# A change to a kernel

A Trainium2 kernel in raw Bass. Each change is traced through the code before it is run; then its result is given, and at the end why.

## The inputs

From the reference program:

~~~python
D_MODEL = 1024
BATCH = 1
SEQ = 1024
DEPTH = 2
DEC_BATCH = 8
DEC_SEQ = 4
PAST_LEN = 256
PAGE_SIZE = 128
N_MIXERS = 2
N_CONV_LAYERS = (DEPTH + 1) // 2
N_ATTN_LAYERS = DEPTH // 2
N_HEADS = 16
HEAD_DIM = D_MODEL // N_HEADS
CONV_WIDTH = 3
D_FF = 2816
Q_BLOCK = 128
NORM_EPS = 1e-6
SB_BIAS_MEAN = -6.0
kernel_name = "hybrid_shortconv_stickbreaking_convffn_step"
_drawn_inputs = setup_inputs
def setup_inputs(seed: int = 0) -> dict:
    key = jax.random.key(seed)
    ks = jax.random.split(key, 24)
    n_pages = PAST_LEN // PAGE_SIZE
    n_used = DEC_BATCH * n_pages
    n_pool = (5 * n_used + 3) // 4
    nrm = jax.random.normal
    f32 = jnp.float32
    d, w = D_MODEL, CONV_WIDTH
    perm = jax.random.permutation(ks[0], n_pool)[:n_used]
    page_table = perm.reshape(DEC_BATCH, n_pages).astype(jnp.int32)
    return {
        "x_prompt": nrm(ks[1], (BATCH, SEQ, d), f32),
        "x_sample": nrm(ks[2], (DEC_BATCH, DEC_SEQ, d), f32),
        "cache_k": nrm(ks[3], (N_ATTN_LAYERS, n_pool, PAGE_SIZE, N_HEADS, HEAD_DIM), f32),
        "cache_v": nrm(ks[4], (N_ATTN_LAYERS, n_pool, PAGE_SIZE, N_HEADS, HEAD_DIM), f32),
        "state_conv": nrm(ks[5], (N_CONV_LAYERS, DEC_BATCH, w - 1, d), f32),
        "state_ffn": nrm(ks[6], (DEPTH, DEC_BATCH, w - 1, D_FF), f32),
        "page_table": page_table,
        "norm_mix": 1.0 + 0.02 * nrm(ks[7], (DEPTH, d), f32),
        "norm_ffn": 1.0 + 0.02 * nrm(ks[8], (DEPTH, d), f32),
        "norm_final": 1.0 + 0.02 * nrm(ks[9], (d,), f32),
        "w_sc_in": nrm(ks[10], (N_CONV_LAYERS, d, 3 * d), f32) * d ** -0.5,
        "w_sc_dw": nrm(ks[11], (N_CONV_LAYERS, w, d), f32) * w ** -0.5,
        "w_sc_out": nrm(ks[12], (N_CONV_LAYERS, d, d), f32) * d ** -0.5,
        "w_qkv": nrm(ks[13], (N_ATTN_LAYERS, d, 3 * d), f32) * d ** -0.5,
        "w_o": nrm(ks[14], (N_ATTN_LAYERS, d, d), f32) * d ** -0.5,
        "sb_bias": SB_BIAS_MEAN + 0.5 * nrm(ks[19], (N_ATTN_LAYERS, N_HEADS), f32),
        "w_ffn_up": nrm(ks[15], (DEPTH, d, 2 * D_FF), f32) * d ** -0.5,
        "w_ffn_dw": nrm(ks[16], (DEPTH, w, D_FF), f32) * w ** -0.5,
        "b_ffn_dw": 0.01 * nrm(ks[17], (DEPTH, D_FF), f32),
        "w_ffn_down": nrm(ks[18], (DEPTH, D_FF, d), f32) * D_FF ** -0.5,
    }
def setup_inputs(seed=0):
    import zlib
    import numpy as np
    out = dict(_drawn_inputs(seed))
    spreads = {}
    factors = {'norm_final': 8.123,
     'sb_bias': 29.728,
     'b_ffn_dw': 8.0,
     'cache_k': 8.0,
     'cache_v': 8.0,
     'w_o': 8.0}
    for name, (base, spread) in spreads.items():
        noise = np.random.default_rng([zlib.crc32(name.encode()), seed]).standard_normal(out[name].shape)
        drawn = base * np.exp(spread * noise) if base else spread * noise
        out[name] = __import__('jax').numpy.asarray(drawn.astype(out[name].dtype))
    for name, factor in factors.items():
        out[name] = (out[name] * factor).astype(out[name].dtype)
    return out
~~~

## The kernel

This version passes the check below. Parts that the changes do not touch are left out, as marked.

~~~python
import concourse.bass as bass
from concourse import mybir
from contextlib import ExitStack
P = 128
D = 1024
KC = D // P
SEQ = 1024
NB, NT = 8, 4
NS = NB * NT
T = SEQ + NS
TJ = 3
TW = T // TJ
# ... lines 13 to 15 left out
H, DH = 16, 64
PAGES, PG = 2, 128
PAST = PAGES * PG
EPS = 1e-6
MASKED = -1e30
N_SC_IN, N_SC_OUT, N_FFN, N_QKV, N_WO = 3 * KC, KC, 3 * FC, 3 * KC, KC
# ... lines 22 to 24 left out
T_QKV = T_FFN0 + N_FFN
# ... lines 26 to 28 left out
RAW, SPLIT = 2, 3
# ... lines 30 to 34 left out
FULL = {}
FREE = {}
def _count():
    full, free = [0, 0], [0, 0]
    def phase(name, full0, full1, free0=None, free1=None):
        FULL[name] = tuple(full)
        FREE[name] = tuple(free)
        full[0] += full0
        full[1] += full1
        free[0] += full0 if free0 is None else free0
        free[1] += full1 if free1 is None else free1
    phase("norm0", 1, 0)
    phase("sc_in", N_SC_IN // 2, N_SC_IN // 2)
    phase("sc_out", KC // 2, KC // 2)
# ... lines 49 to 55 stand in the diff
    phase("norm4", 1, 0)
_count()
# ... lines 58 to 77 stand in the diff
    f32, f32r, bf16, i32 = mybir.dt.float32, mybir.dt.float32r, mybir.dt.bfloat16, mybir.dt.int32
    ACT, ALU = mybir.ActivationFunctionType, mybir.AluOpType
    ds = bass.ds
    ctx = ExitStack()
    with ctx:
        base = -(-nc.sbuf_base // 64) * 64
        arena = nc.sbuf_usable_end - base
        arena -= arena % 64
        ctx.enter_context(nc.sbuf_tensor("arena", [P, arena // 4], f32))
        top = [base]
        def at(offset, name, shape, dt):
            return nc.alloc_sbuf_tensor_at(name, shape, dt, offset=offset)
        def size(shape, dt):
            n = 1
            for d in shape[1:]:
                n *= d
            return -(-n * (2 if dt == bf16 else 4) // 32) * 32
        def sb(name, shape, dt=f32):
            t = at(top[0], name, shape, dt)
            top[0] += size(shape, dt)
            assert top[0] <= base + arena, name
            return t
        x = sb("x", [P, KC, T])
        h_at = top[0]
        h_hi = sb("h_hi", [P, KC, T], f32r)
        h_lo = sb("h_lo", [P, KC, T], f32r)
# ... lines 104 to 108 left out
        ident = sb("ident", [P, P])
        ident_b = sb("ident_b", [P, P], bf16)
        diag_b = sb("diag_b", [P, P], bf16)
# ... lines 112 to 117 left out
        new_sc = sb("new_sc", [P, KC, (1 + NB) * (CW - 1)])
        bias_h = sb("bias_h", [P, 2, H])
# ... lines 120 to 126 stand in the diff
        mixed = sb("mixed", [P, KC, T])
        after_mixed = top[0]
        ext = [sb(f"ext{n}", [P, T + CW - 1]) for n in range(2)]
        smp = [sb(f"smp{n}", [P, NB, CW - 1 + NT]) for n in range(2)]
        y = [sb(f"y{n}", [P, T]) for n in range(2)]
        square = [sb(f"square{n}", [P, T]) for n in range(2)]
        total = sb("total", [P, T])
        c_gate = [sb(f"c_gate{n}", [P, T]) for n in range(2)]
        new_ffn = sb("new_ffn", [P, FC, (1 + NB) * (CW - 1)])
        rstd2 = total
        top[0] = overlay
# ... lines 138 to 163 stand in the diff
        keep_s = [sb(f"keep_s{n}", [P, PAST + NS]) for n in range(2)]
# ... lines 165 to 178 stand in the diff
        w_high = sem("w_high")
        w_split = sem("w_split")
        w_used = sem("w_used")
        full = [sem("full0"), sem("full1")]
        taken = [sem("taken0"), sem("taken1")]
# ... lines 184 to 188 left out
        s_o_rows = sem("s_o_rows")
        s_o_turned = sem("s_o_turned")
        y_gained = sem("y_gained")
        y_by_pool = sem("y_by_pool")
        root_made = sem("root_made")
# ... lines 194 to 206 stand in the diff
        h_ready = sem("h_ready")
        smp_full = sem("smp_full")
        tapped = sem("tapped")
        convolved = sem("convolved")
# ... lines 211 to 217 stand in the diff
        beta_done = sem("beta_done")
        keep_done = sem("keep_done")
# ... lines 220 to 227 stand in the diff
        page_ids = sem("page_ids")
        s_set = sem("s_set")
# ... lines 230 to 242 left out
        block = ctx.enter_context(nc.Block())
        @block.sync
        def _(sp):
# ... lines 246 to 258 left out
            sp.dma_start(tap_ffn[:, :, :], taps_ffn).then_inc(consts, 16)
            sp.dma_start(ident[:, :], ident_in).then_inc(consts, 16)
            sp.dma_start(ident_b[:, :], ident_b_in).then_inc(consts, 16)
            sp.dma_start(diag_b[:, :], mask_diag).then_inc(consts, 16)
            for n in range(2, UNROLL):
                load_tile(n, n % RAW)
            sp.dma_start(new_b[:, :, :], mask_new).then_inc(consts, 16)
            sp.dma_start(bias_h[:, 0, :], bias_heads).then_inc(consts, 16)
            sp.dma_start(bias_r[:, 0:1], bias_rows).then_inc(consts, 16)
            sp.dma_start(st_ffn[:, :, :, :], state_ffn).then_inc(state_loaded, 16)
            early = T_WO + SPLIT + 1
            assert early % UNROLL == 0
            with sp.Fori(1, early // UNROLL) as i:
# ... lines 272 to 278 stand in the diff
                        return sp.value_load(page_row[0:1, ds(i * 8 + n * PAGES + g, 1)],
                                             min_val=0, max_val=cache_k.shape[0] - 1)
                    ids = [page(n, g) for n in (2 * pair, 2 * pair + 1) for g in range(PAGES)]
                    sp.wait_ge(s_scored, i * 2 + (pair + 1))
                    for n in (2 * pair, 2 * pair + 1):
                        for g in range(PAGES):
                            sp.dma_start(page_k[n][:, :, g, :],
                                         cache_k[ds(ids[n % 2 * PAGES + g], 1), :, :, :].rearrange("o p c t -> p (o c) t")).then_inc(page_k_in[n], 16)
                    sp.wait_ge(s_full, i * 2 + (pair + 1))
                    for n in (2 * pair, 2 * pair + 1):
                        for g in range(PAGES):
                            sp.dma_start(page_v[n][:, g, :],
                                         cache_v[ds(ids[n % 2 * PAGES + g], 1), :, :].rearrange("o p n -> p (o n)")).then_inc(page_v_in[n], 16)
# ... lines 292 to 298 left out
        def _(pool):
# ... lines 300 to 313 left out
            for j in range(TJ):
                block = slice(j * TW, (j + 1) * TW)
# ... lines 316 to 322 left out
        def _(pe):
            def three(o, w, c0, hi, lo, first, last, counts=False):
                mm = nc.tensor.matmul(o, w_hi[w][:, c0:c0 + P], hi, start=first, stop=False)
                if counts:
                    mm.then_inc(w_used, 1)
                nc.tensor.matmul(o, w_hi[w][:, c0:c0 + P], lo, start=False, stop=False)
                return nc.tensor.matmul(o, w_lo[w][:, c0:c0 + P], hi, start=False, stop=last)
            def norm_sum(name, nth):
                pe.wait_ge(summed, KC * (nth + 1))
                pe.wait_ge(taken[0], FREE[name][0] + 1)
                for j in range(TJ):
                    mm = nc.tensor.matmul(out[0][:, j, 0:TW], mean[:, :], total[:, j * TW:(j + 1) * TW],
                                          start=True, stop=True)
                mm.then_inc(full[0], 1)
            def linear(tile, ring, s, fill, h_base=None, midway=None):
                pe.wait_ge(w_split, tile + (RAW + 1))
                pe.wait_ge(taken[s], fill + 1)
                for k in range(KC):
                    if h_base is not None:
                        pe.wait_ge(h_ready, h_base + k + 1)
                    for j in range(TJ):
                        mm = three(out[s][:, j, 0:TW], ring, k * P, h_hi[:, k, j * TW:(j + 1) * TW],
                                   h_lo[:, k, j * TW:(j + 1) * TW], k == 0, k == KC - 1,
                                   k == j == 0)
                    if k == 2 and midway is not None:
                        midway()
                mm.then_inc(full[s], 1)
# ... lines 350 to 361 left out
            def down(tile, ring0, k0, name, trip, slot, group, early_release):
# ... lines 363 to 366 left out
                for f, kk in order:
# ... lines 368 to 373 left out
                    for j in range(TJ):
                        mm = three(out[s][:, j, 0:TW], (ring0 + kk) % SPLIT, f * P,
# ... lines 376 to 394 left out
            def sc_in(trip, first):
                for n in range(6):
                    s = (n + 1) % 2
                    linear(trip * 6 + n, n % SPLIT, s, trip * 3 + (FREE["sc_in"][s] + n // 2),
                           H_SC_IN if first and n == 0 else None)
                    if first and n == 0:
                        norm_sum("norm0", 0)
            sc_in(0, True)
            with pe.Fori(1, KC // 2) as i:
# ... lines 404 to 477 stand in the diff
            def sample_scores(bp):
                pe.wait_ge(s_set, bp + 1)
                bank_s = out[1][:, bp % 2, :]
                for b in range(2):
                    slot, rows = 2 * (bp % 2) + b, slice(64 * b, 64 * b + 64)
# ... lines 483 to 499 left out
            def sample_values(bp):
# ... lines 501 to 506 left out
                for b in range(2):
                    slot, rows = 2 * (bp % 2) + b, slice(64 * b, 64 * b + 64)
                    pe.wait_ge(page_v_in[slot], (bp // 2 + 1) * 32)
                    for half in range(2):
                        for g in range(PAGES):
                            mm = nc.tensor.matmul(out[0][rows, half, :], w_ts[:, g, rows],
# ... lines 513 to 515 left out
            def sample_out(bp):
                pe.wait_ge(s_o_rows, bp + 1)
                pe.wait_ge(s_out, bp + 1)
                for c in range(KC):
                    mm = nc.tensor.transpose(score[1][:, c * P:(c + 1) * P], o_rows[:, c * P:(c + 1) * P], ident[:, :])
# ... lines 521 to 536 left out
        def _(act):
            def act_op(o, i, func=ACT.Copy, **kw):
                return nc.scalar.activation(o, i, func, **kw)
# ... lines 540 to 647 left out
            with act.Fori(0, KC // 2) as i:
                for n in range(2):
# ... lines 650 to 656 left out
                    act.wait_ge(taken[s], i * 3 + (FREE["sc_in"][s] + (k + 1) // 2 + 2))
# ... lines 658 to 661 left out
            act.wait_ge(full[0], FULL["sc_out"][0])
            act.wait_ge(taken[1], FREE["sc_out"][1] + 1)
            split_mixed(lambda: act.wait_ge(taken[0], FREE["sc_out"][0] + 1))
            norm(1, "sc_out", 0, False)
            act.preload_act_table(ACT.Silu)
            ffn(0)
            norm(2, "ffn0", FFN_OUT - KC, False)
# ... lines 669 to 721 stand in the diff
                act_op(beta_s[bp % 2][:, :], z, ACT.Sigmoid, bias=bias_r[:, 0:1]).then_inc(s_beta, 1)
# ... lines 723 to 729 stand in the diff
                    sample_sigmoids(bp + 1)
                sample_rows(bp)
# ... lines 732 to 737 left out
            for j in range(TJ):
                act.wait_ge(y_made, Y_BY_DVE * (j + 1))
                act.wait_ge(y_by_pool, (KC - Y_BY_DVE) * (j + 1))
# ... lines 741 to 747 stand in the diff
            for s in range(2):
# ... lines 749 to 755 stand in the diff
            V.memset(mean[:, :], 1.0 / D).then_inc(made, 1)
            V.memset(eps[:, :], EPS).then_inc(made, 1)
            for n in range(2):
                V.memset(ext[n][:, 0:CW - 1], 0.0).then_inc(made, 1)
            def wide(t):
                return t.rearrange("p (a b) -> p a b", a=TJ)
            def norm(nth, add, h_first):
                def low(f):
                    dve.wait_ge(h_high, H_BASE[nth] + f + 1)
                    V.scalar_tensor_tensor(h_lo[:, f, :], x[:, f, :], gain[:, nth, f:f + 1],
                                           h_hi[:, f, :].bitcast(f32), ALU.mult, ALU.subtract).then_inc(h_ready, 1)
# ... lines 767 to 806 left out
            def conv(m, par, tap):
# ... lines 808 to 812 left out
                for n in range(1, CW):
# ... lines 814 to 820 left out
                    last = V.scalar_tensor_tensor(r, q[:, :, n:n + NT], tap(n), r, ALU.mult, ALU.add)
# ... lines 822 to 870 left out
            with dve.Fori(0, KC // 2) as i:
                for n in range(2):
# ... lines 873 to 884 left out
                    dve.wait_ge(taken[s], i * 3 + (FREE["sc_in"][s] + k // 2 + 2))
# ... lines 886 to 889 left out
                    V.tensor_tensor(y[n][:, :], y[n][:, :], rstd[:, :], ALU.mult).then_inc(y_scaled, 1)
                    dve.wait_ge(y_scaled, m + 1)
                    dve.wait_ge(full[s], i * 3 + (FULL["sc_in"][s] + k // 2 + 1))
                    V.tensor_tensor(mixed[:, ds(m, 1), :].rearrange("p o (a b) -> p (o a) b", a=TJ),
                                    y[n][:, :].rearrange("p (a b) -> p a b", a=TJ), result(s),
                                    ALU.mult).then_inc(taken[s], 1)
            split_mixed(H_SC_OUT)
# ... lines 897 to 945 stand in the diff
            def sample_q(bp):
                if bp >= 2:
                    dve.wait_ge(s_scored, bp + 1)
                for h in range(2):
                    rows = slice(DH * h, DH * h + DH)
# ... lines 951 to 955 left out
            def sample_weigh(bp):
# ... lines 957 to 960 left out
                n, w, back = PAST + NS, beta_s[bp % 2], keep_s[bp % 2][:, PAST + NS - 1:0:-1]
# ... lines 962 to 968 left out
            def sample_take(bp):
                dve.wait_ge(s_o_turned, bp + 1)
                for h in range(2):
                    rows = slice(DH * h, DH * h + DH)
# ... lines 973 to 990 left out
            sample_take(NB // 2 - 1)
            for n in range(2):
# ... lines 993 to 998 stand in the diff
            for j in range(TJ):
                block = slice(j * TW, (j + 1) * TW)
                dve.wait_ge(root_made, j + 1)
                V.reciprocal(rstd[:, block], total[:, block]).then_inc(rstd_made, 1)
                dve.wait_ge(rstd_made, 4 + j + 1)
                for f in range(Y_BY_DVE):
                    if j == 0:
                        dve.wait_ge(y_gained, f + 1)
                    V.tensor_tensor(y_rows[:, f, block], y_rows[:, f, block], rstd[:, block], ALU.mult).then_inc(y_made, 1)
def kernel(**inputs):
# ... lines 1009 to 1013 left out
    def by_features(v):
        v = v.reshape(v.shape[:-1] + (v.shape[-1] // P, P))
        return np.moveaxis(np.moveaxis(v, -1, 0), -1, 1)
    def tiles(w, order):
        k, n = w.shape
        t = w.reshape(k // P, P, n // P, P).transpose(2, 1, 0, 3).reshape(n // P, P, k)
        return t[order]
# ... lines 1021 to 1027 stand in the diff
        down = a["w_ffn_down"][layer].reshape(FC, P, D)
        rows = [up[0:4]]
        for g in range(1, PAIRS):
            rows += [up[4 * g:4 * g + 4], down[2 * g - 2:2 * g]]
        return rows + [down[FC - 2:]]
# ... lines 1033 to 1045 left out
    arrays = {
# ... lines 1047 to 1054 left out
        "bias_rows": np.tile(np.repeat(a["sb_bias"].reshape(H), NT), 2).reshape(P, 1),
# ... lines 1056 to 1076 left out
    k_p, k_s = by_tokens(got["k_out"])
    v_p, v_s = by_tokens(got["v_out"])
# ... lines 1079 to 1088 left out
~~~

## The check

Each version is built for the chip and then run in the instruction-level simulator with its race detector on. The run must end, and the outputs must be finite and agree with the reference within bounds. A version can fail by a data race, a semaphore race, a deadlock, NaN or inf, wrong values, a read of memory that it has not written, or a refusal by the build. The simulator fills memory that was never written with NaN and refuses most reads of bytes that still belong to an earlier tile.

## Change 1, to the kernel above

~~~diff
--- before.py
+++ after.py
@@ -49,7 +49,7 @@
     phase("norm1", 1, 0)
     phase("ffn0", FFN_OUT // 2, FFN_OUT // 2)
     phase("norm2", 1, 0)
-    phase("qkv", 2 * KC, KC, 3 * KC, 2 * KC)
+    phase("qkv", 0, 0)
     phase("wo", KC // 2, KC // 2)
     phase("norm3", 1, 0)
     phase("ffn1", FFN_OUT // 2, FFN_OUT // 2)
@@ -58,20 +58,34 @@
 M_SC, M_FFN = 0, (KC, KC + FC)
 H_SC_IN, H_SC_OUT, H_FFN0, H_QKV, H_WO, H_FFN1 = (KC * n for n in range(6))
 QT = SEQ // P
-TILE_ORDER = [QT - 1 - n for n in range(QT)]
-STEPS = [(i, h) for i in TILE_ORDER for h in range(2)]
-UNITS = [(j, first, min(4, i + 1 - first)) for j, (i, h) in enumerate(STEPS) for first in range(0, i + 1, 4)]
-BY_ACT = [STEPS[j][0] >= 4 and first == 0 for j, first, n in UNITS]
-N_STEPS, N_UNITS = len(STEPS), len(UNITS)
-W_T = 4
-AHEAD = W_T - 1
+STEPS = QT
+TILE = [QT - 1 - s for s in range(STEPS)]
+WIDTH = [P * (i + 1) for i in TILE]
+WIDE = [i >= 4 for i in TILE]
+N_WIDE = sum(WIDE)
+CHUNKS = 3 * TJ
+PER_HEAD = 2 * STEPS
+PER_TURN = 2 * (STEPS + N_WIDE)
+PER_SECOND = 2 * N_WIDE
+PER_VALUES = STEPS + N_WIDE
+TURN_0, VALUES_0, FIRST_0, OUT_0 = 4, 5, 1, 1
+def blocks(s, u):
+    return range(4 * u, min(4 * u + 4, TILE[s] + 1))
+def turns(s, u, h):
+    if s < 0:
+        return turns(s + STEPS, u, h) - PER_TURN
+    return 2 * (s + sum(WIDE[:s])) + 2 * u + h + 1
+def values_done(s, u):
+    if s < 0:
+        return values_done(s + STEPS, u) - PER_VALUES
+    return s + 1 + sum(WIDE[:s + u])
+def second_done(s):
+    return 2 * sum(WIDE[:s + 1])
+def pair_count(pair, more=None):
+    if more is None:
+        return lambda per, n: pair * per + n
+    return lambda per, n: pair * (2 * per) + (more * per + n)
 Y_BY_DVE = 5
-def copied(u):
-    return BY_ACT[u], sum(a == BY_ACT[u] for a in BY_ACT[:u + 1])
-def first_unit(j):
-    return min(u for u in range(N_UNITS) if UNITS[u][0] == j)
-def turned_by(j):
-    return 1 + max(u for u in range(N_UNITS) if UNITS[u][0] == j)
 def build(nc, x_in, weights, taps_sc, taps_ffn, state_sc, state_ffn, gains, bias_heads, bias_rows,
           cache_k, cache_v, pages, mask_diag, mask_new, ident_in, ident_b_in,
           y_out, k_out, v_out, conv_out, ffn_out):
@@ -120,7 +134,7 @@
         bias_r = sb("bias_r", [P, 2])
         eps = sb("eps", [P, 1])
         bias_now = [sb(f"bias_now{n}", [P, 1]) for n in range(2)]
-        bias_pair = sb("bias_pair", [P, 2, 2])
+        bias_pair = [sb(f"bias_pair{n}", [P, 2, 2]) for n in range(2)]
         page_row = sb("page_row", [1, NB * PAGES], i32)
         rstd = sb("rstd", [P, T])
         overlay = top[0]
@@ -138,26 +152,27 @@
         a_hi = sb("a_hi", [P, 2, 2, T], f32r)
         a_lo = sb("a_lo", [P, 2, 2, T], f32r)
         assert top[0] == after_mixed
-        q_t = sb("q_t", [P, T])
-        k_t = sb("k_t", [P, T])
-        v_t = sb("v_t", [P, T])
-        v_rows = sb("v_rows", [P, QT, P])
         q_s = sb("q_s", [P, KC, NS])
         k_s = sb("k_s", [P, KC, NS])
         v_s = sb("v_s", [P, KC, NS])
         after_s = top[0]
-        beta = [sb(f"beta{n}", [P, SEQ]) for n in range(2)]
-        keep = [sb(f"keep{n}", [P, SEQ]) for n in range(2)]
+        q_t = [sb(f"q_t{n}", [P, T]) for n in range(2)]
+        k_t = [sb(f"k_t{n}", [P, T]) for n in range(2)]
+        v_t = sb("v_t", [P, T])
+        v_rows = sb("v_rows", [P, QT, P])
+        w_second = [sb(f"w_second{h}", [P, 4, P]) for h in range(2)]
+        top[0] = base
+        beta = [[sb(f"beta{n}{h}", [P, SEQ]) for h in range(2)] for n in range(2)]
+        keep = [sb(f"keep{h}", [P, SEQ]) for h in range(2)]
         prod = sb("prod", [P, SEQ])
-        w_t = [sb(f"w_t{n}", [P, 4, P]) for n in range(W_T)]
+        w_first = [sb(f"w_first{h}", [P, 4, P]) for h in range(2)]
+        assert top[0] <= h_at
         top[0] = h_at
         page_k = [sb(f"page_k{n}", [P, KC, PAGES, PG]) for n in range(4)]
         page_v = [sb(f"page_v{n}", [P, PAGES, D]) for n in range(4)]
         assert top[0] <= h_end
-        top[0] = after_mixed
+        top[0] = after_s
         q_rows = [sb(f"q_rows{n}", [P, KC * (P + 2 * NT)]) for n in range(2)]
-        assert top[0] <= after_s - 3 * size(q_s.shape, f32)
-        top[0] = after_s
         v_new = sb("v_new", [NS, D])
         o_rows = sb("o_rows", [P, D])
         beta_s = [sb(f"beta_s{n}", [P, PAST + NS]) for n in range(2)]
@@ -165,14 +180,18 @@
         prod_s = sb("prod_s", [P, PAST + NS])
         w_ts = sb("w_ts", [P, PAGES + 1, P])
         y_rows = at(h_at, "y_rows", [P, KC, T], f32)
+        x_spill = nc.dram_tensor("x_spill", (KC, P, T), f32, kind="Internal").ap()
         bank = [ctx.enter_context(nc.psum_tensor(f"bank{n}", [P, 3 if n < 2 else 2, 512], f32)) for n in range(3)]
         out = [bank[0], bank[1]]
         spare = bank[2]
         def result(s):
             return out[s][:, :, 0:TW]
         score = [out[1][:, 0:2, :].rearrange("p a b -> p (a b)"), spare[:, :, :].rearrange("p a b -> p (a b)")]
-        turned = [out[1][:, 2, :], out[0][:, 2, :]]
-        attended = out[0][:, 0:2, :].rearrange("p a b -> p (a b)")
+        def projected(n):
+            return out[0][:, n, 0:TW]
+        turned = [out[0][:, 2, :], out[1][:, 2, :]]
+        attended = out[0][:, 1, :]
+        o_s = out[0][:, 0:2, :].rearrange("p a b -> p (a b)")
         def sem(name):
             return ctx.enter_context(nc.semaphore(name))
         raw_loaded = [sem(f"raw_loaded{n}") for n in range(RAW)]
@@ -194,13 +213,21 @@
         consts = sem("consts")
         state_loaded = sem("state_loaded")
         made = sem("made")
-        kv_free = sem("kv_free")
+        x_spilled = sem("x_spilled")
+        x_back = sem("x_back")
+        lin_full = sem("lin_full")
+        lin_taken = sem("lin_taken")
+        q_copied = sem("q_copied")
+        k_copied = sem("k_copied")
+        v_copied = sem("v_copied")
+        k_stored = sem("k_stored")
+        v_stored = sem("v_stored")
+        att_out = sem("att_out")
         negated = sem("negated")
         rstd_made = sem("rstd_made")
         bias_set = sem("bias_set")
         pair_bias_set = sem("pair_bias_set")
         split_begun = sem("split_begun")
-        new_copied = sem("new_copied")
         squared = sem("squared")
         summed = sem("summed")
         h_high = sem("h_high")
@@ -211,7 +238,6 @@
         silued = sem("silued")
         a_high = sem("a_high")
         a_ready = sem("a_ready")
-        kv_stored = sem("kv_stored")
         v_turned = sem("v_turned")
         v_ready = sem("v_ready")
         scored = sem("scored")
@@ -220,8 +246,8 @@
         scanned = sem("scanned")
         weighed = sem("weighed")
         turn_done = sem("turn_done")
-        w_t_by_act = sem("w_t_by_act")
-        w_t_by_dve = sem("w_t_by_dve")
+        first_copied = sem("first_copied")
+        second_copied = sem("second_copied")
         pv_done = sem("pv_done")
         page_k_in = [sem(f"page_k_in{n}") for n in range(4)]
         page_v_in = [sem(f"page_v_in{n}") for n in range(4)]
@@ -272,7 +298,7 @@
                 for u in range(UNROLL):
                     load_tile(i * UNROLL + u, u % RAW)
             sp.wait_ge(page_ids, 16)
-            sp.wait_ge(taken[0], FREE["qkv"][0] + 3 * (KC - 1) + 2 + 1)
+            sp.wait_ge(lin_taken, CHUNKS * KC)
             with sp.Fori(0, 2) as i:
                 for pair in range(2):
                     def page(n, g):
@@ -404,74 +430,115 @@
                 sc_in(i, False)
             tiles_of("sc_out", T_SC_OUT, H_SC_OUT)
             ffn(0)
-            def scores(pair, j):
-                i, h = STEPS[j]
-                rows = slice(DH * h, DH * h + DH)
-                pe.wait_ge(keep_done, pair * N_STEPS + (j + 1))
-                width = P * (i + 1)
+            def scores(count, s, par):
+                i, width = TILE[s], WIDTH[s]
+                pe.wait_ge(keep_done, count(PER_HEAD, 2 * s + 2))
                 for n0 in range(0, width, 512):
                     n1 = min(n0 + 512, width)
-                    nc.tensor.matmul(score[j % 2][:, n0:n1], q_t[rows, i * P:(i + 1) * P], k_t[rows, n0:n1],
-                                     start=True, stop=n1 < width)
-                nc.tensor.matmul(score[j % 2][:, width - P:width], ident_b[:, :], diag_b[:, :],
-                                 start=False, stop=True).then_inc(scored, 1)
-            def unit_copied(pair, u):
-                by_act, n = copied(u)
-                if by_act:
-                    pe.wait_ge(w_t_by_act, pair * sum(BY_ACT) + n)
+                    for h in range(2):
+                        rows = slice(DH * h, DH * h + DH)
+                        nc.tensor.matmul(score[h][:, n0:n1], q_t[par][rows, i * P:(i + 1) * P],
+                                         k_t[par][rows, n0:n1], start=True, stop=n1 < width)
+                for h in range(2):
+                    nc.tensor.matmul(score[h][:, width - P:width], ident_b[:, :], diag_b[:, :],
+                                     start=False, stop=True).then_inc(scored, 1)
+            def project(count, n, bank_n, half=None, h_base=None):
+                w, j = n // TJ, n % TJ
+                ring = (T_QKV + w) % SPLIT
+                for k in range(KC) if half is None else range(half * KC // 2, (half + 1) * KC // 2):
+                    if k == 0 and j == 0:
+                        pe.wait_ge(w_split, count(3, T_QKV + w + (RAW + 1)))
+                    if h_base is not None:
+                        pe.wait_ge(h_ready, h_base + k + 1)
+                    mm = three(projected(bank_n), ring, k * P, h_hi[:, k, j * TW:(j + 1) * TW],
+                               h_lo[:, k, j * TW:(j + 1) * TW], k == 0, k == KC - 1, j == k == 0)
+                    if k == KC - 1:
+                        mm.then_inc(lin_full, 1)
+            def turn(count, s, u):
+                for h in range(2):
+                    if u == 0:
+                        pe.wait_ge(weighed, count(PER_HEAD, 2 * s + h + 2))
+                    if u == 1:
+                        pe.wait_ge(first_copied, count(PER_HEAD, 2 * s + h + 1 + FIRST_0))
+                    elif s == 0:
+                        pe.wait_ge(v_ready, count(2, 2))
+                    elif WIDE[s - 1]:
+                        pe.wait_ge(second_copied, count(PER_SECOND, second_done(s - 1) - 1 + h))
+                    else:
+                        pe.wait_ge(first_copied, count(PER_HEAD, 2 * (s - 1) + h + 1 + FIRST_0))
+                    for b in blocks(s, u):
+                        mm = nc.tensor.transpose(turned[h][:, (b - 4 * u) * P:(b - 4 * u + 1) * P],
+                                                 beta[s % 2][h][:, b * P:(b + 1) * P], ident[:, :])
+                    mm.then_inc(turn_done, 1)
+            def turn_v(count):
+                pe.wait_ge(lin_taken, count(CHUNKS, CHUNKS))
+                pe.wait_ge(first_copied, count(PER_HEAD, FIRST_0))
+                for b in range(QT):
+                    mm = nc.tensor.transpose(turned[b // 4][:, b % 4 * P:(b % 4 + 1) * P],
+                                             v_t[:, b * P:(b + 1) * P], ident[:, :])
+                mm.then_inc(v_turned, 1)
+            def values(count, s, u):
+                i = TILE[s]
+                if u == 0:
+                    pe.wait_ge(first_copied, count(PER_HEAD, 2 * s + 2 + FIRST_0))
+                    if s == 0:
+                        pe.wait_ge(att_out, count(2, OUT_0))
+                    elif s == 4:
+                        pe.wait_ge(att_out, count(2, 1 + OUT_0))
                 else:
-                    pe.wait_ge(w_t_by_dve, pair * (N_UNITS - sum(BY_ACT)) + n)
-            def turn(pair, u):
-                j, first, n = UNITS[u]
-                pe.wait_ge(weighed, pair * N_STEPS + (j + 2))
-                if u >= 2:
-                    unit_copied(pair, u - 2)
-                for b in range(n):
-                    mm = nc.tensor.transpose(turned[u % 2][:, b * P:(b + 1) * P],
-                                             beta[j % 2][:, (first + b) * P:(first + b + 1) * P], ident[:, :])
-                mm.then_inc(turn_done, 1)
-            def values(pair, u):
-                j, first, n = UNITS[u]
-                i, h = STEPS[j]
-                unit_copied(pair, u)
-                for b in range(n):
-                    mm = nc.tensor.matmul(attended[DH * h:DH * h + DH, i * P:(i + 1) * P],
-                                          v_rows[:, first + b, DH * h:DH * h + DH], w_t[u % W_T][:, b, :],
-                                          start=first + b == 0, stop=first + b == i)
+                    pe.wait_ge(second_copied, count(PER_SECOND, second_done(s)))
+                w = (w_first, w_second)[u]
+                for b in blocks(s, u):
+                    for h in range(2):
+                        cols = slice(DH * h, DH * h + DH)
+                        mm = nc.tensor.matmul(attended[cols, i % 4 * P:(i % 4 + 1) * P], v_rows[:, b, cols],
+                                              w[h][:, b - 4 * u, :], start=b == 0, stop=b == i)
                 mm.then_inc(pv_done, 1)
+            def attend(count, after, par):
+                for s in range(STEPS):
+                    if s + 1 < STEPS:
+                        scores(count, s + 1, par)
+                    elif after is not None:
+                        pe.wait_ge(lin_taken, after(CHUNKS, 2 * TJ))
+                        scores(after, 0, 1 - par)
+                    if s == 0:
+                        turn_v(count)
+                    elif WIDE[s - 1]:
+                        values(count, s - 1, 1)
+                    if after is not None:
+                        pe.wait_ge(lin_taken, after(CHUNKS, s))
+                        project(after, s, 0, 0)
+                        if s == STEPS - 1:
+                            project(after, s, 0, 1)
+                    turn(count, s, 0)
+                    if after is not None:
+                        if s == STEPS - 1:
+                            pe.wait_ge(lin_taken, after(CHUNKS, STEPS))
+                            project(after, STEPS, 0)
+                        else:
+                            project(after, s, 0, 1)
+                    values(count, s, 0)
+                    if WIDE[s]:
+                        turn(count, s, 1)
             norm_sum("norm2", 2)
-            with pe.Fori(0, KC) as c:
-                tile = c * 3 + T_QKV
-                f0 = c * 3 + FREE["qkv"][0]
-                f1 = c * 2 + FREE["qkv"][1]
-                def first_scores():
-                    pe.wait_ge(taken[0], f0 + 2)
-                    pe.wait_ge(taken[1], f1 + 2)
-                    scores(c, 0)
-                    scores(c, 1)
-                pe.wait_ge(taken[1], f1 + 1)
-                linear(tile, T_QKV % SPLIT, 0, f0, H_QKV)
-                linear(tile + 1, (T_QKV + 1) % SPLIT, 1, f1)
-                linear(tile + 2, (T_QKV + 2) % SPLIT, 0, f0 + 1, None, first_scores)
-                for u in range(-AHEAD, N_UNITS):
-                    ahead = u + AHEAD
-                    if ahead < N_UNITS:
-                        j, first, _ = UNITS[ahead]
-                        if first == 0 and j + 2 < N_STEPS:
-                            scores(c, j + 2)
-                        turn(c, ahead)
-                    if u == -AHEAD:
-                        pe.wait_ge(taken[0], f0 + 3)
-                        for b in range(QT):
-                            mm = nc.tensor.transpose(attended[:, b * P:(b + 1) * P],
-                                                     v_t[:, b * P:(b + 1) * P], ident[:, :])
-                        mm.then_inc(v_turned, 1)
-                    if u == 0:
-                        pe.wait_ge(v_ready, c + 1)
-                    if u >= 0:
-                        values(c, u)
+            first = pair_count(0)
             pe.wait_ge(taken[0], FREE["wo"][0] + 1)
             pe.wait_ge(taken[1], FREE["wo"][1] + 1)
+            for n in range(CHUNKS):
+                if n >= 2:
+                    pe.wait_ge(lin_taken, n - 1)
+                project(first, n, n % 2, None, H_QKV if n == 0 else None)
+                if n == 2 * TJ:
+                    pe.wait_ge(lin_taken, 2 * TJ)
+                    scores(first, 0, 0)
+            with pe.Fori(0, (KC - 2) // 2) as i:
+                for q in range(2):
+                    attend(pair_count(i, q), pair_count(i, q + 1), q)
+            attend(pair_count(KC - 2), pair_count(KC - 1), 0)
+            attend(pair_count(KC - 1), None, 1)
+            pe.wait_ge(att_out, 2 * KC + OUT_0)
+            pe.wait_ge(keep_done, PER_HEAD * KC + 2)
+            pe.wait_ge(v_copied, KC)
             for c in range(KC):
                 mm = nc.tensor.transpose(score[1][0:NS, c * P:(c + 1) * P], v_s[:, c, :], ident[:, :])
             mm.then_inc(s_vturned, 1)
@@ -669,53 +736,79 @@
             act.wait_ge(negated, 2)
             act.wait_ge(stored, 32)
             act.preload_act_table(ACT.Sigmoid)
-            with act.Fori(0, KC) as c:
-                def new_tokens(dst, src):
-                    act_op(dst[:, ds(c, 1), :].rearrange("p o t -> p (o t)"), src[:, SEQ:T]).then_inc(new_copied, 1)
-                def sigmoids(j):
-                    i, h = STEPS[j]
-                    width = P * (i + 1)
-                    act.wait_ge(scored, c * N_STEPS + (j + 1))
-                    if j >= 2:
-                        act.wait_ge(turn_done, c * N_UNITS + turned_by(j - 2))
-                    act_op(beta[j % 2][:, 0:width], score[j % 2][:, 0:width], ACT.Sigmoid,
-                           bias=bias_pair[:, 0, h:h + 1]).then_inc(beta_done, 1)
-                    act.wait_ge(scanned, c * N_STEPS + (j + 1))
-                    act_op(keep[j % 2][:, 0:width], score[j % 2][:, 0:width], ACT.Sigmoid, scale=-1.0,
-                           bias=bias_pair[:, 1, h:h + 1]).then_inc(keep_done, 1)
-                def copy_turned(u):
-                    act.wait_ge(turn_done, c * N_UNITS + (u + 1))
-                    if u >= W_T:
-                        act.wait_ge(pv_done, c * N_UNITS + (u - W_T + 1))
-                    n = UNITS[u][2]
-                    act_op(w_t[u % W_T][:, 0:n, :].rearrange("p a b -> p (a b)"),
-                           turned[u % 2][:, 0:n * P]).then_inc(w_t_by_act, 1)
-                act.wait_ge(taken[0], c * 3 + (FREE["qkv"][0] + 2))
-                act_op(bias_pair[:, :, :], bias_h[:, :, ds(c * 2, 2)]).then_inc(pair_bias_set, 1)
-                new_tokens(q_s, q_t)
-                act.wait_ge(taken[1], c * 2 + (FREE["qkv"][1] + 2))
-                act.dma_start(k_out[ds(c, 1), :, :].rearrange("o p t -> p (o t)"), k_t[:, :]).then_inc(kv_stored, 16)
-                new_tokens(k_s, k_t)
-                act.wait_ge(new_copied, c * 3 + 2)
-                act.wait_ge(pair_bias_set, c + 1)
-                sigmoids(0)
-                sigmoids(1)
-                act.wait_ge(taken[0], c * 3 + (FREE["qkv"][0] + 3))
-                act.dma_start(v_out[ds(c, 1), :, :].rearrange("o p t -> p (o t)"), v_t[:, :]).then_inc(kv_stored, 16)
-                new_tokens(v_s, v_t)
-                act.wait_ge(v_turned, c + 1)
-                act_op(v_rows[:, :, :].rearrange("p a b -> p (a b)"), attended).then_inc(v_ready, 1)
-                for j in range(N_STEPS):
-                    if BY_ACT[first_unit(j)]:
-                        copy_turned(first_unit(j))
-                    if j + 2 < N_STEPS:
-                        sigmoids(j + 2)
-                act.wait_ge(pv_done, c * N_UNITS + N_UNITS)
-                act_op(mixed[:, ds(c, 1), SEQ // 2:SEQ].rearrange("p o t -> p (o t)"),
-                       attended[:, SEQ // 2:SEQ]).then_inc(taken[1], 1)
-                act.wait_ge(kv_stored, c * 32 + 32)
-                act.wait_ge(new_copied, c * 3 + 3)
-                act.sem_inc(kv_free, 1)
+            def new_tokens(count, dst, src, copied):
+                act_op(dst[:, ds(count(1, 0), 1), :].rearrange("p o t -> p (o t)"), src[:, SEQ:T]).then_inc(copied, 1)
+            def bias_of(count, par):
+                act_op(bias_pair[par][:, :, :], bias_h[:, :, ds(count(2, 0), 2)]).then_inc(pair_bias_set, 1)
+                act.wait_ge(pair_bias_set, count(1, 1))
+            def store_k(count, par):
+                act.wait_ge(lin_taken, count(CHUNKS, TJ))
+                act.dma_start(k_out[ds(count(1, 0), 1), :, :].rearrange("o p t -> p (o t)"),
+                              k_t[par][:, :]).then_inc(k_stored, 16)
+                new_tokens(count, k_s, k_t[par], k_copied)
+            def keep_q(count, par):
+                act.wait_ge(lin_taken, count(CHUNKS, 2 * TJ))
+                new_tokens(count, q_s, q_t[par], q_copied)
+            def store_v(count):
+                act.wait_ge(lin_taken, count(CHUNKS, CHUNKS))
+                act.dma_start(v_out[ds(count(1, 0), 1), :, :].rearrange("o p t -> p (o t)"),
+                              v_t[:, :]).then_inc(v_stored, 16)
+                new_tokens(count, v_s, v_t, v_copied)
+            def sigmoids(count, s, par):
+                for h in range(2):
+                    width = WIDTH[s]
+                    act.wait_ge(scored, count(PER_HEAD, 2 * s + h + 1))
+                    before = s - 2
+                    act.wait_ge(turn_done, count(PER_TURN, turns(before, int(WIDE[before]), h) + TURN_0))
+                    act_op(beta[s % 2][h][:, 0:width], score[h][:, 0:width], ACT.Sigmoid,
+                           bias=bias_pair[par][:, 0, h:h + 1]).then_inc(beta_done, 1)
+                    act.wait_ge(scanned, count(PER_HEAD, 2 * s + h + 1))
+                    act_op(keep[h][:, 0:width], score[h][:, 0:width], ACT.Sigmoid, scale=-1.0,
+                           bias=bias_pair[par][:, 1, h:h + 1]).then_inc(keep_done, 1)
+            def copy_first(count, s):
+                n = len(blocks(s, 0))
+                act.wait_ge(pv_done, count(PER_VALUES, values_done(s - 1, 0) + VALUES_0))
+                for h in range(2):
+                    act.wait_ge(turn_done, count(PER_TURN, turns(s, 0, h) + TURN_0))
+                    act_op(w_first[h][:, 0:n, :].rearrange("p a b -> p (a b)"),
+                           turned[h][:, 0:n * P]).then_inc(first_copied, 1)
+            def take_attended(count, s, u, half):
+                act.wait_ge(pv_done, count(PER_VALUES, values_done(s, u) + VALUES_0))
+                act_op(mixed[:, ds(count(1, 0), 1), 512 * half:512 * half + 512].rearrange("p o t -> p (o t)"),
+                       attended).then_inc(att_out, 1)
+            def attend(count, after, par):
+                for s in range(STEPS):
+                    if s == 0:
+                        store_v(count)
+                    if s + 1 < STEPS:
+                        sigmoids(count, s + 1, par)
+                    elif after is not None:
+                        bias_of(after, 1 - par)
+                        sigmoids(after, 0, 1 - par)
+                    if s == 4:
+                        take_attended(count, 3, 1, 1)
+                    copy_first(count, s)
+                    if s == 4 and after is not None:
+                        store_k(after, 1 - par)
+                    if s == STEPS - 1:
+                        if after is not None:
+                            keep_q(after, 1 - par)
+                        take_attended(count, s, 0, 0)
+            for f in range(KC):
+                act.dma_start(x_spill[f, :, :], x[:, f, :]).then_inc(x_spilled, 16)
+            first = pair_count(0)
+            store_k(first, 0)
+            keep_q(first, 0)
+            bias_of(first, 0)
+            act.wait_ge(x_spilled, 16 * KC)
+            sigmoids(first, 0, 0)
+            with act.Fori(0, (KC - 2) // 2) as i:
+                for q in range(2):
+                    attend(pair_count(i, q), pair_count(i, q + 1), q)
+            attend(pair_count(KC - 2), pair_count(KC - 1), 0)
+            attend(pair_count(KC - 1), None, 1)
+            for f in range(KC):
+                act.dma_start(x[:, f, :], x_spill[f, :, :]).then_inc(x_back, 16)
             def sample_sigmoids(bp):
                 act.wait_ge(s_scored, bp + 3)
                 z = out[1][:, bp % 2, 0:PAST + NS]
@@ -723,7 +816,7 @@
                 act_op(keep_s[bp % 2][:, :], z, ACT.Sigmoid, scale=-1.0, bias=bias_r[:, 1:2]).then_inc(s_keep, 1)
             def sample_rows(bp):
                 act.wait_ge(s_full, bp + 3)
-                act_op(o_rows[:, :], attended).then_inc(s_o_rows, 1)
+                act_op(o_rows[:, :], o_s).then_inc(s_o_rows, 1)
             sample_sigmoids(0)
             for bp in range(NB // 2):
                 if bp + 1 < NB // 2:
@@ -741,7 +834,8 @@
                 act.dma_start(y_out[:, :, j * TW:(j + 1) * TW].rearrange("f p t -> p f t"),
                               y_rows[:, :, j * TW:(j + 1) * TW]).then_inc(stored, 16)
             act.wait_ge(stored, 16 * (3 + TJ))
-            act.wait_ge(kv_stored, 32 * KC)
+            act.wait_ge(k_stored, 16 * KC + 16)
+            act.wait_ge(v_stored, 16 * KC)
         @block.vector
         def _(dve):
             V = nc.vector
@@ -749,7 +843,13 @@
                 dve.sem_inc(taken[s], 1)
             dve.sem_inc(scanned, 2)
             dve.sem_inc(keep_done, 2)
-            dve.sem_inc(kv_free, 1)
+            dve.sem_inc(k_stored, 16)
+            dve.sem_inc(k_copied, 1)
+            dve.sem_inc(q_copied, 1)
+            dve.sem_inc(turn_done, TURN_0)
+            dve.sem_inc(pv_done, VALUES_0)
+            dve.sem_inc(first_copied, FIRST_0)
+            dve.sem_inc(att_out, OUT_0)
             dve.sem_inc(s_out, 1)
             dve.sem_inc(a_ready, 2)
             dve.sem_inc(weighed, 1)
@@ -897,49 +997,78 @@
             norm(1, lambda f: add_x(f, "sc_out", f, 0), False)
             last_add = ffn(0)
             norm(2, last_add, False)
-            with dve.Fori(0, KC) as c:
-                def take(dst, s, full_nth, scale=None):
-                    dve.wait_ge(full[s], full_nth + 1)
-                    if scale is None:
-                        V.tensor_tensor(wide(dst[:, :]), result(s), wide(rstd[:, :]), ALU.mult).then_inc(taken[s], 1)
-                    else:
-                        V.scalar_tensor_tensor(wide(dst[:, :]), result(s), scale, wide(rstd[:, :]),
-                                               ALU.mult, ALU.mult).then_inc(taken[s], 1)
-                def copy_turned(u):
-                    dve.wait_ge(turn_done, c * N_UNITS + (u + 1))
-                    if u >= W_T:
-                        dve.wait_ge(pv_done, c * N_UNITS + (u - W_T + 1))
-                    n = UNITS[u][2]
-                    V.tensor_copy(w_t[u % W_T][:, 0:n, :].rearrange("p a b -> p (a b)"),
-                                  turned[u % 2][:, 0:n * P]).then_inc(w_t_by_dve, 1)
-                def weigh(j):
-                    i = STEPS[j][0]
-                    width = P * (i + 1)
-                    dve.wait_ge(beta_done, c * N_STEPS + (j + 1))
-                    dve.wait_ge(keep_done, c * N_STEPS + (j + 3))
-                    dve.wait_ge(weighed, c * N_STEPS + (j + 1))
-                    back = keep[j % 2][:, width - 1:0:-1]
-                    V.tensor_tensor_scan(prod[:, width - 1:0:-1], back, back, 1.0,
-                                         ALU.mult, ALU.bypass).then_inc(scanned, 1)
-                    dve.wait_ge(scanned, c * N_STEPS + (j + 3))
-                    V.tensor_tensor(beta[j % 2][:, 0:width - 1], beta[j % 2][:, 0:width - 1], prod[:, 1:width],
-                                    ALU.mult).then_inc(weighed, 1)
-                dve.wait_ge(kv_free, c + 1)
-                take(q_t, 0, c * 2 + FULL["qkv"][0], DH ** -0.5)
-                take(k_t, 1, c + FULL["qkv"][1])
-                weigh(0)
-                weigh(1)
-                take(v_t, 0, c * 2 + (FULL["qkv"][0] + 1))
-                for u in range(N_UNITS):
-                    if not BY_ACT[u]:
-                        copy_turned(u)
-                    j, first, _ = UNITS[u]
-                    if u + 1 < N_UNITS and UNITS[u + 1][0] == j + 1 and j + 2 < N_STEPS:
-                        weigh(j + 2)
-                dve.wait_ge(pv_done, c * N_UNITS + N_UNITS)
-                V.tensor_copy(mixed[:, ds(c, 1), 0:SEQ // 2].rearrange("p o t -> p (o t)"),
-                              attended[:, 0:SEQ // 2]).then_inc(taken[0], 1)
-            dve.wait_ge(kv_free, KC + 1)
+            def take(count, n, par, reuse):
+                j = n % TJ
+                block = slice(j * TW, (j + 1) * TW)
+                if reuse is not None and n == 0:
+                    dve.wait_ge(k_stored, reuse(16, 16))
+                    dve.wait_ge(k_copied, reuse(1, 1))
+                if reuse is not None and n == TJ:
+                    dve.wait_ge(q_copied, reuse(1, 1))
+                if reuse is not None and n == 2 * TJ:
+                    dve.wait_ge(v_stored, reuse(16, 16))
+                    dve.wait_ge(v_copied, reuse(1, 1))
+                bank_n = 0 if reuse is not None else n % 2
+                dve.wait_ge(lin_full, count(CHUNKS, n + 1))
+                if n // TJ == 1:
+                    V.scalar_tensor_tensor(q_t[par][:, block], projected(bank_n), DH ** -0.5, rstd[:, block],
+                                           ALU.mult, ALU.mult).then_inc(lin_taken, 1)
+                else:
+                    dst = k_t[par] if n < TJ else v_t
+                    V.tensor_tensor(dst[:, block], projected(bank_n), rstd[:, block], ALU.mult).then_inc(lin_taken, 1)
+            def copy_second(count, s):
+                n = len(blocks(s, 1))
+                dve.wait_ge(pv_done, count(PER_VALUES, values_done(s - 1 if s else 3 - STEPS, 1) + VALUES_0))
+                for h in range(2):
+                    dve.wait_ge(turn_done, count(PER_TURN, turns(s, 1, h) + TURN_0))
+                    V.tensor_copy(w_second[h][:, 0:n, :].rearrange("p a b -> p (a b)"),
+                                  turned[h][:, 0:n * P]).then_inc(second_copied, 1)
+            def copy_v(count):
+                dve.wait_ge(v_turned, count(1, 1))
+                for n in range(2):
+                    V.tensor_copy(v_rows[:, 4 * n:4 * n + 4, :].rearrange("p a b -> p (a b)"),
+                                  turned[n]).then_inc(v_ready, 1)
+            def weigh(count, s, h):
+                n, width, w = 2 * s + h, WIDTH[s], beta[s % 2][h]
+                dve.wait_ge(beta_done, count(PER_HEAD, n + 1))
+                dve.wait_ge(keep_done, count(PER_HEAD, n + 3))
+                dve.wait_ge(weighed, count(PER_HEAD, n + 1))
+                back = keep[h][:, width - 1:0:-1]
+                V.tensor_tensor_scan(prod[:, width - 1:0:-1], back, back, 1.0,
+                                     ALU.mult, ALU.bypass).then_inc(scanned, 1)
+                dve.wait_ge(scanned, count(PER_HEAD, n + 3))
+                V.tensor_tensor(w[:, 0:width - 1], w[:, 0:width - 1], prod[:, 1:width],
+                                ALU.mult).then_inc(weighed, 1)
+            def attend(count, after, par):
+                for s in range(STEPS):
+                    if s and after is not None:
+                        take(after, s - 1, 1 - par, count)
+                    if s and WIDE[s - 1]:
+                        copy_second(count, s - 1)
+                    weigh(count, s, 1)
+                    if s == 0:
+                        copy_v(count)
+                    if s + 1 < STEPS:
+                        weigh(count, s + 1, 0)
+                    elif after is not None:
+                        take(after, s, 1 - par, count)
+                        weigh(after, 0, 0)
+                        take(after, s + 1, 1 - par, count)
+            first = pair_count(0)
+            for n in range(CHUNKS):
+                take(first, n, 0, None)
+            weigh(first, 0, 0)
+            with dve.Fori(0, (KC - 2) // 2) as i:
+                for q in range(2):
+                    attend(pair_count(i, q), pair_count(i, q + 1), q)
+            attend(pair_count(KC - 2), pair_count(KC - 1), 0)
+            attend(pair_count(KC - 1), None, 1)
+            dve.wait_ge(pv_done, PER_VALUES * KC + VALUES_0)
+            dve.wait_ge(q_copied, KC + 1)
+            dve.wait_ge(k_copied, KC + 1)
+            dve.wait_ge(v_copied, KC)
+            dve.wait_ge(k_stored, 16 * KC + 16)
+            dve.wait_ge(v_stored, 16 * KC)
             for n in range(2):
                 V.memset(q_rows[n][:, :], 0.0).then_inc(made, 1)
             dve.wait_ge(made, 6)
@@ -993,6 +1122,7 @@
                 V.memset(ext[n][:, 0:CW - 1], 0.0).then_inc(made, 1)
             dve.wait_ge(made, 8)
             split_mixed(H_WO)
+            dve.wait_ge(x_back, 16 * KC)
             norm(3, lambda f: add_x(f, "wo", f, 0), False)
             last_add = ffn(1)
             norm(4, last_add, False)
@@ -1021,7 +1151,7 @@
     tokens = np.concatenate([a["x_prompt"].reshape(SEQ, D), a["x_sample"].reshape(NS, D)])
     chunks = np.arange(KC)
     sc_in = tiles(a["w_sc_in"][0], np.stack([KC + chunks, 2 * KC + chunks, chunks], 1).ravel())
-    qkv = tiles(a["w_qkv"][0], np.stack([chunks, KC + chunks, 2 * KC + chunks], 1).ravel())
+    qkv = tiles(a["w_qkv"][0], np.stack([KC + chunks, chunks, 2 * KC + chunks], 1).ravel())
     def ffn(layer):
         hidden = np.arange(FC)
         up = tiles(a["w_ffn_up"][layer], np.stack([hidden, FC + hidden], 1).ravel())
~~~

### Trace

1. Hunks in order.
- `phase("qkv", 0, 0)`: the QKV phase no longer counts on `full`/`taken`. Step tables, `turns`, `values_done` and `pair_count` arrive.
- `bias_pair` becomes two. `q_t`, `k_t` are doubled. `beta` (2x2), `keep`, `prod`, `w_first` go over `x`; `w_second` is placed after `v_rows`. `q_rows` moves to `after_s`, and `x_spill` is a DRAM tensor.
- PSUM: `projected(n)` = `out[0]` bank n, `attended` = `out[0]` bank 1, `turned` = bank 2 of each, `o_s` = the old two banks.
- New semaphores: `lin_*`, `*_copied`, `k_stored`, `v_stored`, `att_out`, `x_spilled`, `x_back`, `first_copied`, `second_copied`.
- SP waits on `lin_taken`. PE, ACT and DVE attention loops are rewritten. `x_back` wait precedes `norm(3)`. The host orders tiles K, Q, V.

2. Space. The new overlay on `x` is 4*4096 + 2*4096 + 4096 + 2*2048 = 32768 bytes, against 8*1056*4 = 33792, so `assert top[0] <= h_at` holds. From `after_mixed`, 3072 + 5*4224 + 4096 + 4096 = 32384 bytes is less than the old layout took there.

3. Is `x` saved before `beta` overwrites it? ACT issues eight spills, then `act.wait_ge(x_spilled, 16 * KC)` asks for the whole total, 128. The DVE read of `x` for `h_lo` raises `h_ready`; PE waits for k = 0..7, and `scored` follows. DVE writes `prod` only after `beta_done`. Restoring starts after ACT's last `take_attended` waits for `pv_done` 12*8+5, by which time PE has read all `beta` and `w_first`. DVE waits for the full `x_back`. The `x` path closes.

4. Projection banks. In the prologue chunk n uses bank n%2 and waits for `lin_taken` n-1, hence chunk n-2 has been taken. Inside `attend` only bank 0 is used: `project(after, s, 0, 0)` waits for `after(CHUNKS, s)`, and chunk 8 waits for 8. The first write of `attended` (bank 1) comes behind `turn_v`, whose `lin_taken` 9 covers chunk 7. A half-finished group in bank 0 meets no other start flag, since turned blocks use bank 2 and values use bank 1.

5. Values by hand. `values_done(0,0)`=1, (0,1)=2, (1,0)=3, (3,1)=8, (4,0)=9, (7,0)=12, matching PE's order. For s=0 `copy_second` asks `values_done(-5,1)` + 5 = 8-12+5 = 1; in pair 1 it asks 13 = 8+5, the prior pair's (3,1). Tiles 7..4 fill the four column blocks of `attended`, and s=4 waits `att_out` for the first copy into half 1. Tiles 3..0 then go to half 0. A `first_mm` at b=0 clears bits of finished blocks only; (s,1) follows (s,0) before the next start.

6. Turns by hand. `turns(-2,0,h)` + 4 = 2*(6+4)+h+1-24+4 = h+1, met by the initial 4. For s=4 PE waits `second_copied` 7 and 8, both raised by `copy_second(3)`. At u=1 `first_copied` 2s+h+2 is exactly head h's copy. These counts agree.

7. Can the handover between pairs lock? At PE s=7, `scores(after, 0)` needs `lin_taken` 6, given by DVE's take of chunk 5 at s=6. It also needs `keep_done` from sigmoids(7), which need scans (6,h), all earlier. DVE at s=7 takes chunk 6, weighs (7,1), takes chunk 7, then weighs the next (0,0), whose sigmoids need the issued scores and, for head 0, turn(6,0) and scan (7,0), all earlier. Chunk 8 follows `turn(7,0)`, which needs (7,1) weighed. No cycle shows. The dynamic loop covers pairs 0..5, followed by 6 with parity 0 and 7 with parity 1.

8. Weights. Tiles K, Q, V have ring slots `(T_QKV + w) % SPLIT`, and each pair uses three, so the slot is constant across pairs. `w_used` fires once per tile at j = k = 0. SP waits for 72 takes before overlaying `h_hi` with pages. These close.

9. Reuse of `v_t`. DVE asks `v_stored` for `reuse(16, 16)`: in pair c, 16c+16. Store c+1 follows takes that follow this wait, so only one V store is in flight. This one is exact.

10. Reuse of `k_t`. `dve.sem_inc(k_stored, 16)` starts the count at 16. Store 0 is issued in the prologue. In pair 0, `take(after, 0, 1, count)` waits `k_stored` >= 16, which the initial value meets, so it does not wait for store 0. Store 1 is issued in pair 0 at s=4 behind `lin_taken` 12 only. ACT has no `k_stored` wait until the end. In pair 1, DVE writes `k_t[0]` after `k_stored` >= 32, intended to mean store 0.

11. Does anything finish store 0 before store 1 begins? `act.wait_ge(x_spilled, 16 * KC)` concerns other DMAs. `k_copied` concerns the ACT copy. Completion on the ACT queue is not FIFO: the Trainium skill's DMA page says engines post their +1 independently, and warns that two in-flight DMAs sharing one semaphore can let a wait pass before the earlier one has landed. If nothing else finishes store 0 first, then with 16 initial, 8 from store 0 and 8 from store 1 the wait passes at 32. `k_t[0]` could then be rewritten while store 0 reads it.

12. A middle trip: pair 4, wait 16*4+16 = 80. Stores 3 and 4 may both be outstanding when store 4 is issued, as store 4 was issued behind a wait on stores up to 2. The same counts recur each pair. The final waits, 16*KC+16, ask for the total and are sound.

13. Sample phase. `q_rows` covers `q_t` and part of `k_t`; the DVE memset waits for all `pv_done`, `*_copied`, `k_stored` and `v_stored` totals. PE waits `att_out` 17 and `keep_done` 130 before reusing PSUM. `v_new`'s writer is left out; no finding rests on it.

14. Weighing. Arithmetic, PSUM and ordering hold; the suspected fault is the single `k_stored` for two alternating buffers with two stores possibly in flight. It would be met first as a wait that different DMAs' increments can satisfy, with a data race on `k_t` as its consequence. Long compute separates the stores, so values would likely stay right, and a checker treating one queue's DMAs as ordered would let it through. The forecast is a semaphore race, with real room for a pass.

Verdict before the run: it fails with a semaphore race (chance of passing: 42 in 100).

### Result

The version passed the check. It also gave the right result on a Trainium2 chip.

## Why change 1 passed

A near version failed with a data race:

~~~text
RaceCondition: Single-core race (core 0)
READ(q_t0_97) without proper synchronization with prior op WRITE(q_t0_97) which is DVE instruction #466, but this READ is only synchronized with DVE instructions through #465.
Prior Instruction I-10312 : DVE TensorScalarPtr wait:S[lin_full]>=6 out=[dt.float32@q_t0_97_set+704:[[1056, 128], [1, 352]]] in=[dt.float32@bank0_set+512:[[1536, 128], [1, 352]], 0.125, dt.float32@rstd_78_set+704:[[1056, 128], [1, 352]]] op0=AluOpType.mult reverse0=False op1=AluOpType.mult reverse1=False apply_transpose=False is_tensor_scalar_addr=False is_scalar_tensor_tensor=True is_tensor_tensor_scan=False negate_second_output=False  update:S[lin_taken]++1
[cut]
~~~

From that version to this one (the hunks that bear on the fault; 6 others are left out):

~~~diff
--- before.py
+++ after.py
@@ -530,4 +530,5 @@
                 project(first, n, n % 2, None, H_QKV if n == 0 else None)
                 if n == 2 * TJ:
+                    pe.wait_ge(lin_taken, 2 * TJ)
                     scores(first, 0, 0)
             with pe.Fori(0, (KC - 2) // 2) as i:
~~~

The easiest place to break is the prologue's first score product. After chunk 6 is projected, `scores(first, 0, 0)` reads `q_t[0]` columns 896 to 1024 (`TILE[0]` is 7). Those lie in the third Q chunk, columns 704 to 1056, which DVE writes in `take` with n = 5. The only earlier `lin_taken` wait is `pe.wait_ge(lin_taken, n - 1)`. At n = 6 it asks for 5, so chunks 0 to 4 are covered and chunk 5 is not.

`pe.wait_ge(lin_taken, 2 * TJ)` asks for 6. The near version lacked it. Its message names I-10312, which waits `lin_full` >= 6, writes `q_t0` from +704, and is DVE #466, while the read is ordered only through #465. The reader is cut; it is likely the PE score matmul, since ACT's `keep_q` already waits for `CHUNKS * 0 + 2 * TJ`, also 6. The rule that decides it comes from the message and the code: a counting wait must include the last producer read.

Inside `attend` the same need is met by `pe.wait_ge(lin_taken, after(CHUNKS, 2 * TJ))`. The `x` overlay holds through `x_spilled` at 128 and the full `x_back`.

The trace in hindsight. Steps 11 and 14 failed as a forecast. They took the DMA page's shared-semaphore warning as a verdict. For pair 1 to pass 32 wrongly, some engine must still lack store 0's increment while others have already posted store 1's, which was issued in pair 0 at s = 4. A strongly ordered increment also covers that engine's own earlier writes. The count arithmetic in steps 10 and 12 is correct, and the passing version still has this pattern: the checker did not report it and the chip run was right.

No step visited `if n == 2 * TJ:` in the prologue. Step 4 counted chunks for bank reuse only, and step 7 counted `lin_taken` 6 for the later pairs only. Setting n = 6 in `n - 1` against `q_t` columns 896 to 1024 would have shown that the added wait is the one that matters.

To carry over. When a projection is cut into chunks with one counter, take the highest column each consumer reads, find the chunk that writes it, and compare its count with the consumer's wait, in the prologue as well as in the loop. Report a DMA semaphore shared by two possibly overlapping stores as a chip hazard where a wait asks for less than their total and nothing that the waiter has passed shows the earlier store landed, apart from the forecast of what the checker will say.
